# A change to a kernel

A Trainium2 kernel in Tile. Each change is traced through the code before it is run; then its result is given, and at the end why.

## The inputs

From the reference program:

~~~python
D_MODEL = 2048
BATCH = 1
SEQ = 256
DEPTH = 2
HEAD_DIM = 64
RWKV_HEADS = 12
ATTN_HEADS = 12
GMLP_GROUPS = 8
RWKV_WIDTH = RWKV_HEADS * HEAD_DIM
ATTN_WIDTH = ATTN_HEADS * HEAD_DIM
GMLP_WIDTH = GMLP_GROUPS * HEAD_DIM
MIX_WIDTH = RWKV_WIDTH + ATTN_WIDTH + GMLP_WIDTH
DECAY_LORA = 64
AICL_LORA = 64
GATE_LORA = 128
RWKV_COLS = 3 * RWKV_WIDTH + DECAY_LORA + AICL_LORA + GATE_LORA
ATTN_COLS = 3 * ATTN_WIDTH
GMLP_COLS = 2 * GMLP_WIDTH
IN_COLS = RWKV_COLS + ATTN_COLS + GMLP_COLS
DIL_PAIRS = ((128, 1), (512, 4), (2048, 16))
Q_BLOCK = 128
ROPE_THETA = 500000.0
ROT_DIM = HEAD_DIM // 4
GMLP_CHUNK = 128
D_FF = 5632
CONV_WIDTH = 3
NORM_EPS = 1e-6
GN_EPS = 1e-5
RWKV_LN_EPS = 64e-5
DECAY_SCALE = math.exp(-0.5)
NEG_INF = -1e30
kernel_name = "hybrid_rwkv7_dilated_attn_gmlp_trunk"
_drawn_inputs = setup_inputs
def setup_inputs(seed: int = 0) -> dict:
    key = jax.random.key(seed)
    keys = jax.random.split(key, 32)
    counter = [0]
    def nxt():
        kk = keys[counter[0]]
        counter[0] += 1
        return kk
    f32 = jnp.float32
    nrm = lambda shape, scale: scale * jax.random.normal(nxt(), shape, f32)
    gain = lambda shape: 1.0 + nrm(shape, 0.05)
    L, D = DEPTH, D_MODEL
    return {
        "x": jax.random.normal(nxt(), (BATCH, SEQ, D), f32),
        "positions": jnp.broadcast_to(jnp.arange(SEQ, dtype=jnp.int32), (BATCH, SEQ)),
        "norm_mix_pre": gain((L, D)),
        "norm_mix_post": gain((L, D)),
        "norm_ffn_pre": gain((L, D)),
        "norm_ffn_post": gain((L, D)),
        "w_in": nrm((L, D, IN_COLS), D ** -0.5),
        "rwkv_mu": jax.random.uniform(nxt(), (L, RWKV_COLS), f32),
        "rwkv_w0": nrm((L, RWKV_WIDTH), 1.0),
        "rwkv_w2": nrm((L, DECAY_LORA, RWKV_WIDTH), DECAY_LORA ** -0.5),
        "rwkv_a0": nrm((L, RWKV_WIDTH), 0.5),
        "rwkv_a2": nrm((L, AICL_LORA, RWKV_WIDTH), AICL_LORA ** -0.5),
        "rwkv_g2": nrm((L, GATE_LORA, RWKV_WIDTH), GATE_LORA ** -0.5),
        "rwkv_k_k": 0.85 + nrm((L, RWKV_WIDTH), 0.05),
        "rwkv_k_a": gain((L, RWKV_WIDTH)),
        "rwkv_r_k": nrm((L, RWKV_HEADS, HEAD_DIM), 0.1),
        "rwkv_ln_g": gain((L, RWKV_WIDTH)),
        "rwkv_ln_b": nrm((L, RWKV_WIDTH), 0.02),
        "attn_norm_g": gain((L, ATTN_WIDTH)),
        "gmlp_ln_g": gain((L, GMLP_WIDTH)),
        "gmlp_ln_b": nrm((L, GMLP_WIDTH), 0.02),
        "gmlp_ws": nrm((L, GMLP_GROUPS, GMLP_CHUNK, GMLP_CHUNK), GMLP_CHUNK ** -0.5),
        "gmlp_bs": 1.0 + nrm((L, GMLP_GROUPS, GMLP_CHUNK), 0.1),
        "gmlp_norm_g": gain((L, GMLP_WIDTH)),
        "w_out": nrm((L, MIX_WIDTH, D), MIX_WIDTH ** -0.5),
        "ffn_up": nrm((L, D, 2 * D_FF), D ** -0.5),
        "ffn_conv_w": nrm((L, CONV_WIDTH, 2 * D_FF), CONV_WIDTH ** -0.5),
        "ffn_conv_b": nrm((L, 2 * D_FF), 0.02),
        "ffn_down": nrm((L, D_FF, D), D_FF ** -0.5),
    }
def setup_inputs(seed=0):
    import zlib
    import numpy as np
    out = dict(_drawn_inputs(seed))
    spreads = {}
    factors = {'rwkv_k_k': 8.0, 'rwkv_ln_b': 5.201, 'gmlp_ln_g': 3.288, 'gmlp_ln_b': 8.0}
    for name, (base, spread) in spreads.items():
        noise = np.random.default_rng([zlib.crc32(name.encode()), seed]).standard_normal(out[name].shape)
        drawn = base * np.exp(spread * noise) if base else spread * noise
        out[name] = __import__('jax').numpy.asarray(drawn.astype(out[name].dtype))
    for name, factor in factors.items():
        out[name] = (out[name] * factor).astype(out[name].dtype)
    return out
~~~

## The kernel

This version passes the check below. Parts that the changes do not touch are left out, as marked.

~~~python
import math
from contextlib import ExitStack
import numpy as np
import concourse.bass as bass
import concourse.tile as tile
from concourse import mybir
from concourse._compat import with_exitstack
F32 = mybir.dt.float32
F32R = mybir.dt.float32r
F16 = mybir.dt.float16
BF16 = mybir.dt.bfloat16
I32 = mybir.dt.int32
U8 = mybir.dt.uint8
AF = mybir.ActivationFunctionType
ALU = mybir.AluOpType
AX = mybir.AxisListType
P = 128
D = 2048
S = 256
L = 2
HD = 64
RW = 768
AW = 768
GW = 512
NP = 6
RCOLS = 2560
ACOLS = 2304
GCOLS = 1024
DFF = 5632
NU = DFF // P
KT = D // P
GRP = 11
NORM_EPS = 1e-6
GN_EPS = 1e-5
LN_EPS = 64e-5
DECAY = math.exp(-0.5)
THETA = 500000.0
NEG = -1e30
OSHAPE = (128, 2, 2048)
PC = dict(npre=0, nffn=16, mu=32, a0=52, kk=58, ka=64, rk=70, an=76, gn=82, bs=86)
NPC = 94
NCV = 352
PR = dict(lng=0, lnb=768, glng=1536, glnb=2048, nmp=2560, nfp=4608)
NPR = 6656
CS = dict(ident=0, tri=128, lnc=258, ind=642, inv=644)
NCS = 652
LEVELS = [1, 2, 4, 8, 16, 32, 64]
@with_exitstack
def tile_trunk(ctx, tc, x_d, xt_d, pos_d, cst_d, lvl_d, pcol_d, pcv_d, prow_d,
               win_r, win_t, wo1, wo2, wup, wdn, w2_d, a2_d, g2_d, gws_d, out_d):
    nc = tc.nc
    V, A, G, T = nc.vector, nc.scalar, nc.gpsimd, nc.tensor
    PS = bass.MemoryType.PSUM
    NB, RB = 4, 3
    const = ctx.enter_context(tc.tile_pool(name="const", bufs=1))
    wp = ctx.enter_context(tc.tile_pool(name="wp", bufs=NB))
    sm = ctx.enter_context(tc.tile_pool(name="sm", bufs=2))
    pmm = ctx.enter_context(tc.tile_pool(name="pmm", bufs=4, space=PS))
    pmx = ctx.enter_context(tc.tile_pool(name="pmx", bufs=4, space=PS))
    ctx.enter_context(tc.manual_schedule())
    def f(ap):
        return ap.bitcast(F32)
    chunks = []
    steps = []
    live = []
    st = dict(dma=0, hi=0, lo=0, done=0)
    raws, whl, extra = {}, {}, {}
    def emit_dma(upto=1 << 30):
        while st["dma"] < min(len(chunks), st["lo"] + RB, upto):
            w = st["dma"]
            src, n = chunks[w]
            raws[w] = wp.tile([P, 1024], F32, name="raw", bufs=RB)
            nc.sync.dma_start(raws[w][:, :n], src)
            st["dma"] += 1
    def emit_hi():
        w = st["hi"]
        if w == len(chunks):
            return
        if w in extra:
            pair = extra[w]()
            if pair is None:
                return
            hi, lo = pair
        elif sum(v not in extra for v in range(st["done"], w)) < NB:
            hi = wp.tile([P, 1024], F32R, name="whi")
            lo = wp.tile([P, 1024], F32R, name="wlo")
        else:
            return
        emit_dma()
        n = chunks[w][1]
        A.copy(hi[:, :n], raws[w][:, :n])
        whl[w] = (hi, lo)
        st["hi"] += 1
    def emit_lo():
        w = st["lo"]
        if w < st["hi"]:
            n = chunks[w][1]
            hi, lo = whl[w]
            V.tensor_tensor(lo[:, :n], raws.pop(w)[:, :n], f(hi[:, :n]), op=ALU.subtract)
            st["lo"] += 1
            emit_dma()
    def weight(ahead=0):
        while st["lo"] <= st["done"] + ahead:
            emit_hi()
            emit_lo()
        return whl[st["done"] + ahead]
    def mid():
        emit_hi()
        slot()
    def weight_done():
        del whl[st["done"]]
        st["done"] += 1
        emit_lo()
    def spawn(g):
        live.append(g)
    def slot():
        for g in list(live):
            try:
                next(g)
            except StopIteration:
                live.remove(g)
    def boost():
        emit_hi()
        emit_lo()
    def drain():
        while live:
            slot()
    def step(srcs, fn):
        chunks.extend(srcs)
        steps.append(fn)
    x = const.tile([P, 2, D], F32, name="x")
    cst = const.tile([P, NCS], F32, name="cst")
    pcols = [const.tile([P, NPC], F32, name=f"pcol{l}") for l in range(L)]
    nc.scalar.dma_start(pcols[0], pcol_d[0])
    ones = const.tile([P, 1], F32, name="ones")
    V.memset(ones, 1.0)
    A.copy(const.tile([P, 1], F32, name="table"), ones)
    pos_i = const.tile([P, 2], I32, name="pos_i")
    lvl = const.tile([P, 6, P], BF16, name="lvl")
    msk = const.tile([P, 2 * P], U8, name="msk")
# ... lines 141 to 144 left out
    warm = const.tile([P, 256], BF16, name="warm")
    V.memset(warm, 0.0)
    mhalf = const.tile([P, 24], F32, name="mhalf")
    G.memset(mhalf, -0.5)
    ident_h = const.tile([P, P], F16, name="ident_h")
    sin = const.tile([P, 16], F32, name="sin")
    cos = const.tile([P, 16], F32, name="cos")
    def setup(lvl8):
# ... lines 153 to 161 left out
        pos_f = const.tile([P, 2], F32, name="pos_f")
        V.tensor_copy(pos_f, pos_i)
        ang = const.tile([P, 16], F32, name="ang")
# ... lines 165 to 168 left out
        kr = const.tile([P, 16], F32, name="kr")
        magic = 12582912.0
        for period in (2 * math.pi * 4096, 2 * math.pi):
# ... lines 172 to 175 left out
            for bits in (7, 7, 9, 0):
                if bits:
                    q = 2.0 ** (math.floor(math.log2(rest)) + 1 - bits)
                    c = math.floor(rest / q) * q
                else:
                    c = rest
                rest -= c
# ... lines 183 to 187 left out
        A.activation(cos, ang, AF.Sin, scale=0.5)
        yield
        V.tensor_tensor(cos, cos, cos, op=ALU.mult)
        V.tensor_scalar(cos, cos, -2.0, 1.0, op0=ALU.mult, op1=ALU.add)
    def rsqrt(out, ssq, scale, eps):
        n = ssq.shape[-1]
        t = sm.tile([P, 24], F32, name="rs_t")
        V.tensor_scalar(t[:, :n], ssq, scale, eps, op0=ALU.mult, op1=ALU.add)
        G.tensor_tensor(out, t[:, :n], mhalf[:, :n], op=ALU.pow)
    def sumsq(src, acc, n, junk=None):
        if junk is None:
            junk = pmx.tile([P, 512], F32, name="junk", tag="mx")[:, :n]
        A.activation(junk, src, AF.Square, accum_out=acc)
    def t_block(src, gain):
        ps = pmx.tile([P, S], F32, name="ps_t", tag="mx")
        for i in range(2):
            T.transpose(ps[:, i * P:(i + 1) * P], src(i), ident)
        ah = const.tile([P, S], F32R, name="act_hi", bufs=KT)
        al = const.tile([P, S], F32R, name="act_lo", bufs=KT)
        if gain is None:
            A.copy(ah, ps)
            V.tensor_tensor(al, ps, f(ah), op=ALU.subtract)
        else:
            A.activation(ah, ps, AF.Copy, scale=gain)
            V.scalar_tensor_tensor(al, ps, gain, f(ah), op0=ALU.mult, op1=ALU.subtract)
        return ah, al
    def big(n, name):
        return sm.tile([P, 2, ACOLS], F32, name=name, tag="big", bufs=1)[:, :, :n]
    rows_bc = {}
    ready = dict(banks=0)
    def take(n):
        while ready["banks"] + n > 4:
            slot()
        ready["banks"] += n
    def column(o, l):
        return pcols[l][:, o:o + 1]
    def split_hi(act, src, gain):
        ah = const.tile([P, S], F32R, name="act_hi", bufs=KT)
        al = const.tile([P, S], F32R, name="act_lo", bufs=KT)
        A.activation(ah, src, AF.Copy, scale=gain)
        act.append((ah, al))
    def split_lo(act, kt, src, gain):
        ah, al = act[kt]
        V.scalar_tensor_tensor(al, src, gain, f(ah), op0=ALU.mult, op1=ALU.subtract)
    def keep_warm(n):
        ps = pmx.tile([P, 256], F32, name="ps_w0", tag="mx")
        for _ in range(2 * n):
            T.matmul(ps, warm[:, :P], warm, start=True, stop=True)
    def refresh(yg, yl, rs, c, i, on_dve=True, out=False):
        cc = slice(c * 512, (c + 1) * 512)
        y = yg[:, i, cc] if c < 3 else yl[i]
        if on_dve:
            V.scalar_tensor_tensor(x[:, i, cc], y, rs[i], x[:, i, cc], op0=ALU.mult, op1=ALU.add)
        else:
            A.activation(y, y, AF.Copy, scale=rs[i])
            G.tensor_tensor(x[:, i, cc], x[:, i, cc], y, op=ALU.add)
        if out:
            nc.sync.dma_start(out_d[:, i, cc], x[:, i, cc])
    class Wave:
        def __init__(self, tiles, act):
            self.tiles, self.act = tiles, act
            self.base = st["done"]
            self.outs = [t[1]() for t in tiles]
        def part(self, kts, high):
            for kt in kts:
                for e in range(2):
                    hi, lo = weight(self.base + (e if kt < 8 else 2 + e) - st["done"])
                    c = slice(kt % 8 * P, (kt % 8 + 1) * P)
                    ah, al = self.act[kt]
                    if high:
                        T.matmul(self.outs[e], hi[:, c], ah, start=kt == 0, stop=False)
                        T.matmul(self.outs[e], lo[:, c], ah, start=False, stop=False)
                    else:
                        T.matmul(self.outs[e], hi[:, c], al, start=False, stop=kt == 15)
        def done(self):
            for t, ps in zip(self.tiles, self.outs):
                t[2](ps)
    def wave_chunks(tiles, post_in):
        if hasattr(post_in, "room"):
            for q in post_in.rooms:
                extra[len(chunks) + q] = lambda q=q: post_in.room(q)
        chunks.extend((t[0][:, h * 1024:(h + 1) * 1024], 1024) for h in range(2) for t in tiles)
    def rows_of(ss, wait=4):
        tot = ss
        if len(ss.shape) == 3:
            tot = sm.tile([P, 2], F32, name="sst")
            V.tensor_reduce(tot, ss, axis=AX.X, op=ALU.add)
        rstd = sm.tile([P, 2], F32, name="rstd")
        rsqrt(rstd, tot, 1.0 / D, NORM_EPS)
        def row():
            for _ in range(wait):
                yield
            ps = pmx.tile([P, S], F32, name="ps_b1", tag="mx")
            for i in range(2):
                T.transpose(ps[:, i * P:(i + 1) * P], rstd[:, i:i + 1].to_broadcast([P, P]), ident)
            bc = sm.tile([P, S], F32, name="bc", bufs=1)
            A.copy(bc, ps)
            rows_bc["rstd"], rows_bc["bc"] = rstd, bc
        spawn(row())
    def stat(ss, c, junk):
        for i in range(2):
            cc = slice(c * 512, (c + 1) * 512)
            sumsq(x[:, i, cc], ss[:, i, c:c + 1], 512, junk[:, i, cc])
    def opening(gain0, act, tiles):
        xt = sm.tile([P, KT, S], F32, name="xt", tag="big", bufs=1)
        def load(c):
            nc.sync.dma_start(xt[:, 4 * c:4 * c + 4], xt_d[:, 4 * c:4 * c + 4])
# ... lines 295 to 302 left out
        keep_warm(16)
        wave = Wave(tiles, act)
        for c in range(4):
            kts = range(4 * c, 4 * c + 4)
            for kt in kts:
                split_hi(act, xt[:, kt], column(PC[gain0] + kt, 0))
            for kt in kts:
                split_lo(act, kt, xt[:, kt], column(PC[gain0] + kt, 0))
            G.tensor_tensor(q[:, c], q[:, c], q[:, c], op=ALU.mult)
            wave.part(kts, True)
# ... lines 313 to 321 left out
        def stats():
# ... lines 323 to 330 left out
            ss = pmx.tile([P, 2], F32, name="ps_ss", tag="mx")
            for i in range(2):
                T.matmul(ss[:, i:i + 1], q[:, 0, i * P:(i + 1) * P], ones, start=True, stop=True)
            rows_of(ss, 2)
            lvl8 = sm.tile([P, 8 * P], F32, name="lvl8", tag="big", bufs=1)
            nc.gpsimd.dma_start(lvl8, lvl_d)
# ... lines 337 to 339 left out
            for c in range(4):
                for _ in range(12):
                    yield
                nc.scalar.dma_start(x[:, :, c * 512:(c + 1) * 512], x_d[:, :, c * 512:(c + 1) * 512])
        spawn(stats())
        wave.done()
    def boundary(l, gain0, act, post, tiles):
        if post is None:
            return opening(gain0, act, tiles)
        rows_bc.clear()
        yg, yl, rs, (early, stats), close = post
        ss = sm.tile([P, 2, 4], F32, name="ss")
        banks = {}
        def update(c, i, on_dve=True):
            if i or c not in early:
                refresh(yg, yl, rs, c, i, on_dve)
        def tr(g, i):
            if i == 0:
                banks[g] = pmm.tile([P, 2, S], F32, name="ps_t", tag="mm")
            for q in range(2):
                kt = 2 * g + q
                T.transpose(banks[g][:, q, i * P:(i + 1) * P], x[:, i, kt * P:(kt + 1) * P], ident)
        def his(g, g_):
            for kt in range(2 * g, 2 * g_ + 2):
                split_hi(act, banks[kt // 2][:, kt % 2], column(PC[gain0] + kt, l))
        def los(g, g_):
            for kt in range(2 * g, 2 * g_ + 2):
                split_lo(act, kt, banks[kt // 2][:, kt % 2], column(PC[gain0] + kt, l))
        wave = Wave(tiles, act)
        stats[1]()
        keep_warm(10)
        update(0, 0)
        update(2, 0, False)
        update(3, 0, False)
        tr(0, 0)
        tr(1, 0)
        update(0, 1)
        update(2, 1, False)
        tr(0, 1)
        tr(1, 1)
        his(0, 1)
        update(1, 0)
        update(1, 1)
        los(0, 1)
        emit_lo()
# ... lines 385 to 389 left out
        his(2, 3)
        update(3, 1)
        los(2, 3)
        wave.part(range(2, 4), True)
# ... lines 394 to 412 left out
        emit_lo()
        stat(ss, 0, yg)
        wave.part(range(10, 12), True)
        wave.part(range(8, 12), False)
        stat(ss, 1, yg)
        emit_hi()
        wave.part(range(12, 16), True)
        wave.part(range(12, 16), False)
        emit_lo()
        stat(ss, 2, yg)
        stat(ss, 3, yg)
        weight_done()
        emit_hi()
        weight_done()
        rows_of(ss)
        wave.done()
        close()
    def final(post):
        yg, yl, rs, (early, stats), close = post
        stats[1]()
        for c in (1, 2, 3, 0):
            refresh(yg, yl, rs, c, 1, c > 0, True)
        close()
    def ws_step(src, act, out, after):
        def fn():
            ps = out()
            for h in range(2):
                hi, lo = weight()
                for k in range(8):
                    kt = h * 8 + k
                    c = slice(k * P, (k + 1) * P)
                    ah, al = act[kt]
                    T.matmul(ps, hi[:, c], ah, start=kt == 0, stop=False)
                    T.matmul(ps, hi[:, c], al, start=False, stop=False)
                    T.matmul(ps, lo[:, c], ah, start=False, stop=kt == 15)
                    if k == 3:
                        mid()
                weight_done()
                if h == 0:
                    slot()
            after(ps)
            slot()
        step([(src[:, h * 1024:(h + 1) * 1024], 1024) for h in range(2)], fn)
    def as_steps(src, off, act, k0, nk, n, after, tail=0, more=False, late=0, hold=False):
        box = {}
        blocks = [(0, slice(0, n)), (1, slice(0, n))]
        if tail:
            blocks[1:] = [(1, slice(0, n // 2)), (1, slice(n // 2, n))]
        per = 1024 // n
        ds_ = [0] * (nk % per > 0) + list(range(nk % per, nk, per))
        def mm(i, sub, hi, lo, k, kt):
            ah, al = act[k0 + kt]
            ps = box["ps"][i, sub.start]
            c = slice(k * n + sub.start, k * n + sub.stop)
            t = slice(i * P, (i + 1) * P)
            T.matmul(ps, ah[:, t], hi[:, c], start=kt == 0, stop=False)
            T.matmul(ps, ah[:, t], lo[:, c], start=False, stop=False)
            T.matmul(ps, al[:, t], hi[:, c], start=False, stop=kt == nk - 1)
        def alloc():
            take(late)
            box["ps"] = {(i, sub.start): pmm.tile([P, 512], F32, name="ps_as", tag="mm")[:, :sub.stop - sub.start]
                         for i, sub in blocks}
        def chunk(d, m):
            def fn():
                if d == 0:
                    alloc()
                hi, lo = weight()
                for k in range(m):
                    for i, sub in blocks:
                        mm(i, sub, hi, lo, k, d + k)
                    if k == (m - 1) // 2:
                        mid()
                del whl[st["done"]]
                st["done"] += 1
                held = hold and d + m == nk - tail * per
                if d + m == nk:
                    if more and not held:
                        emit_hi()
                    for i, sub in blocks:
                        after(i, box["ps"][i, 0])
                if not held:
                    emit_lo()
                    if more:
# ... lines 496 to 498 left out
        def last():
            group = parts[-tail:]
            if tail == len(parts):
                alloc()
            ws = [weight(q) for q in range(tail)]
            for i, sub in blocks:
                for w, (d, m) in zip(ws, group):
                    for k in range(m):
                        mm(i, sub, *w, k, d + k)
                after(i, box["ps"][i, sub.start], sub)
            for _ in group:
                del whl[st["done"]]
                st["done"] += 1
        parts = [(d, nk % per if n_ == 0 and nk % per else per) for n_, d in enumerate(ds_)]
        res = [([(src[:, off + d * n: off + (d + m) * n], m * n)], chunk(d, m)) for d, m in parts]
        if tail:
            res[-tail:] = [(sum((r[0] for r in res[-tail:]), []), last)]
        return res
    def add(items):
        for srcs, fn in items:
            step(srcs, fn)
    def mixing(l, post_in):
        pcol = pcols[l]
        env = {}
        act, yact = [], []
        es = ExitStack()
        pair_done = [False] * NP
        stage = [0] * NP
        def col(nm, j=0):
            return pcol[:, PC[nm] + j:PC[nm] + j + 1]
        def tmp(nm, shape, bufs=2, dt=F32, tag=None):
            return env["mp"].tile(shape, dt, name=nm, tag=tag or nm, bufs=bufs)
        def rows(t, nm, *ap):
            nc.gpsimd.dma_start(t, bass.AP(tensor=prow_d.tensor, offset=prow_d.offset + l * NPR + nm,
                                           ap=[[0, P], *ap]))
            return t
        def start():
            boundary(l, "npre", act, post_in(), first)
            mp = env["mp"] = es.enter_context(tc.tile_pool(name=f"mp{l}", bufs=1))
            w2 = env["w2"] = mp.tile([P, 1024], F32, name="w2")
            queue = nc.scalar if l == 0 else nc.gpsimd
            queue.dma_start(w2[:65, :RW], w2_d[l])
            a2 = env["a2"] = mp.tile([P, 1024], F32, name="a2")[:, :RW]
            queue.dma_start(a2[64:128], a2_d[l])
            g2 = env["g2"] = mp.tile([P, RW], F32, name="g2")
            queue.dma_start(g2, g2_d[l])
            omm = env["omm"] = mp.tile([P, 20], F32, name="omm")
            G.tensor_scalar(omm, pcol[:, PC["mu"]:PC["mu"] + 20], -1.0, 1.0, op0=ALU.mult, op1=ALU.add)
            hka = env["hka"] = mp.tile([P, 2, NP], F32, name="hka")
            G.tensor_scalar(hka[:, 0], pcol[:, PC["ka"]:PC["ka"] + NP], 0.5, None, op0=ALU.mult)
            G.tensor_scalar(hka[:, 1], pcol[:, PC["ka"]:PC["ka"] + NP], -0.5, 1.0, op0=ALU.mult, op1=ALU.add)
            ha0 = env["ha0"] = mp.tile([P, NP], F32, name="ha0")
            G.tensor_scalar(ha0, pcol[:, PC["a0"]:PC["a0"] + NP], 0.5, None, op0=ALU.mult)
            rki = env["rki"] = mp.tile([P, NP, 2], F32, name="rki")
            G.tensor_tensor(rki, ind[:, None, :].to_broadcast([P, NP, 2]),
                            pcol[:, PC["rk"]:PC["rk"] + NP, None].to_broadcast([P, NP, 2]), op=ALU.mult)
            env["wa"] = mp.tile([P, S], F32, name="wa")
            env["glo"] = mp.tile([P, S], F32, name="glo")
            env["sig"] = mp.tile([P, 2, RW], F32, name="sig")
            env["vt"] = mp.tile([P, 2, RW], F32, name="vt")
            env["bon"] = mp.tile([P, 2, 12], F32, name="bon")
            spl = mp.tile([P, D], F32R, name="spl", tag="rows")
# ... lines 561 to 563 left out
            for nm, nb, shape in (("St", 2, [P, 2, HD]), ("A", 1, [P, 4, P]), ("Aqb", 2, [P, 4, P]),
                                  ("Aak", 2, [P, 4, P]), ("Aqk", 2, [P, 4, P])):
                for b in range(nb):
                    t = mp.tile(shape, F32, name=f"{nm}{b}", tag=nm, bufs=nb)
                    G.memset(t, 0.0)
                    env[nm, b] = t
        def shifted(ps, t, out, done, counted):
            while "bc" not in rows_bc or env.get("shifts", 0) == 2:
                yield
            env["shifts"] = env.get("shifts", 0) + 1
            o = out()
            while o is None:
                yield
                o = out()
            p = tmp("p", [P, S])
            V.tensor_tensor(p, ps, rows_bc["bc"], op=ALU.mult)
            ready["banks"] -= counted
            yield
            A.activation(o, p, AF.Copy, scale=env["omm"][:, t:t + 1])
            yield
            V.scalar_tensor_tensor(o[:, 1:], p[:, :S - 1], col("mu", t), o[:, 1:], op0=ALU.mult, op1=ALU.add)
            env["shifts"] -= 1
            if done is not None:
                yield
                yield from done()
        def rw(t, out, done=None, pool=None):
            def alloc():
                if pool is None:
                    take(1)
                return (pool or pmm).tile([P, 512], F32, name="ps_r", tag="mx" if pool else "mm")[:, :S]
            return (win_r[l, t], alloc,
                    lambda ps: spawn(shifted(ps, t, out, done, pool is None)))
        def rw_tile(t, out, done=None):
            src, alloc, after = rw(t, out, done)
            ws_step(src, act, alloc, after)
        def lora_w():
            for _ in range(4 * l):
                yield
            lora1 = tmp("lora1", [P, S], tag="kk")[:65]
# ... lines 603 to 606 left out
            for i in range(2):
                for h in range(2):
                    ps = pmx.tile([P, 384], F32, name="ps_w", tag="mx")
# ... lines 610 to 615 left out
        def lora_g():
            glo = env["glo"]
            A.activation(glo, glo, AF.Tanh, scale=0.5)
            V.tensor_scalar(glo, glo, 0.5, 0.5, op0=ALU.mult, op1=ALU.add)
            yield
        def bc4(m):
            return m[:, None, :].to_broadcast([P, 4, P])
        def bc2(m):
            return m[:, None, :].to_broadcast([P, 2, P])
        mst, min_ = msk[:, 0:P], msk[:, P:2 * P]
        krv = {}
        def pair(j):
            k, r, v = krv[j]
            sig, vt, Y, wa, a2 = env["sig"], env["vt"], env["sig"], env["wa"], env["a2"]
            jc = slice(j * P, (j + 1) * P)
            while not (env.get("sig_ok") and ready.get("tables")) or (j > 0 and stage[j - 1] < 1):
                yield
            cs = pmx.tile([P, 2, 256], F32, name="ps_c", tag="mx")
            for c in range(2):
                T.matmul(cs[:, c, :129], sig[:, c, jc], tri, start=True, stop=True)
            EL = tmp("EL", [P, 2, 129])
            EN = tmp("EN", [P, 2, 129])
# ... lines 638 to 644 left out
            pa = pmx.tile([P, S], F32, name="ps_a", tag="mx")
            T.matmul(pa, a2[64:128, jc], wa[64:128], start=True, stop=True)
            pn = pmx.tile([P, 2, 2], F32, name="ps_n", tag="mx")
# ... lines 648 to 660 left out
            rb = tmp("rb", [P, 2, 2, HD], 3, tag="t")
            V.tensor_copy(rb, rn.rearrange("p (a b) -> p a b", a=2)[:, :, :, None].to_broadcast([P, 2, 2, HD]))
            yield
            pb = pmx.tile([P, S], F32, name="ps_b", tag="mx")
            for c in range(2):
                T.transpose(pb[:, c * P:(c + 1) * P], rb[:, c].rearrange("p a b -> p (a b)"), ident)
            pv = pmx.tile([P, 2, P], F32, name="ps_v", tag="mx")
            for c in range(2):
                T.transpose(pv[:, c], v[:, c * P:(c + 1) * P], ident)
            V.tensor_tensor(kk, kk, pb, op=ALU.mult)
            A.copy(vt[:, :, jc], pv)
            rk = tmp("rk", [P, S], 3, tag="t")
            G.tensor_tensor(rk, r, kp, op=ALU.mult)
            yield
            AR = tmp("AR", [P, 2, 2, P])
# ... lines 676 to 682 left out
            prk = pmx.tile([P, 2, 2], F32, name="ps_rk", tag="mx")
# ... lines 684 to 690 left out
            ARf = AR.rearrange("p c q t -> p c (q t)")
            while j > 0 and stage[j - 1] < 1.5:
                yield
            def high(src):
                for h in range(2):
                    A.copy(Sp[hs[h], h], src[hs[h]])
            def low(src):
                for h in range(2):
                    V.tensor_tensor(Sp[hs[1 - h], h], src[hs[h]], f(Sp[hs[h], h]), op=ALU.subtract)
            def products(ps):
                for h in range(2):
                    for c in range(2):
                        T.matmul(ps[h][:, c], Sp[:, h, c], Mv[:, h, c], start=True, stop=False)
                        T.matmul(ps[h][:, c], Sp[hs[h], h, c], Lo[hs[h], c], start=False, stop=True)
# ... lines 705 to 721 left out
            ps1 = [pmx.tile([P, 2, 2 * P], F32, name="ps_1", tag="mx") for _ in range(2)]
# ... lines 723 to 732 left out
            X = tmp("X", [P, 4, P], 2, F16)
            M = tmp("M", [P, 4, P], 3, F16, "MQ")
# ... lines 735 to 738 left out
            pk = pmx.tile([P, 2, P], F32, name="ps_k", tag="mx")
# ... lines 740 to 744 left out
            ps3 = [pmx.tile([P, 2, 2 * P], F32, name="ps_3", tag="mx") for _ in range(2)]
# ... lines 746 to 750 left out
            px = pmx.tile([P, 4, P], F32, name="ps_x", tag="mx")
# ... lines 752 to 754 left out
            M = tmp("M", [P, 4, P], 3, F16, "MQ")
# ... lines 756 to 758 left out
            def empty():
                q = tmp("Q", [P, 4, P], 3, F16, "MQ")
                G.memset(q, 0.0)
                return q
            Qn = empty()
            for b in range(1, 6):
                nb = LEVELS[b]
                def half(t, e, u=slice(0, 4)):
                    v = t[:, u].rearrange("p u (n e b) -> p u n e b", e=2, b=nb)[:, :, :, e]
                    return v.rearrange("p u n b -> p (u n) b")
                def unit(ps, u):
                    return ps[:, u:u + 1].rearrange("p u (n b) -> p (u n) b", b=nb)
                def whole(ps):
                    return ps.rearrange("p u (n b) -> p (u n) b", b=nb)
                pq = pmx.tile([P, 4, HD], F32, name="ps_q", tag="mx")
                Q = Qn
# ... lines 775 to 777 left out
                if b < 5:
                    M = tmp("M", [P, 4, P], 3, F16, "MQ")
                    V.tensor_tensor(M, Ah, bc4(lvl[:, b + 1]), op=ALU.mult)
                yield
                pd = pmx.tile([P, 2, 4, HD], F32, name="ps_dx", tag="mx")
# ... lines 783 to 792 left out
            pq = pmx.tile([P, 4, P], F32, name="ps_q", tag="mx")
            for u in range(4):
                T.matmul(pq[dn, u, up], Ah[up, u, dn], X[up, u, up], start=True, stop=True)
            Q = tmp("Q", [P, 4, P], 3, F16, "MQ")
            A.copy(Q[dn, :, up], pq[dn, :, up])
            yield
            pd = pmx.tile([P, 4, P], F32, name="ps_dx", tag="mx")
# ... lines 800 to 805 left out
            px = pmx.tile([P, 4, P], F32, name="ps_x2", tag="mx")
# ... lines 807 to 814 left out
            R = tmp("R", [P, 4, P], 3, F16, "MQ")
# ... lines 816 to 818 left out
            px = pmx.tile([P, 4, P], F32, name="ps_x3", tag="mx")
# ... lines 820 to 822 left out
            for c in range(2):
                vs = [vt[:, c, j * P + h * HD: j * P + (h + 1) * HD] for h in range(2)]
                pr = pmx.tile([P, 2, HD], F32, name="ps_rr", tag="mx")
# ... lines 826 to 828 left out
                if c:
                    ps = pmx.tile([P, 2, 2, HD], F32, name="ps_r2", tag="mx")
# ... lines 831 to 838 left out
                pu = pmx.tile([P, 2, HD], F32, name="ps_u", tag="mx")
                for h in range(2):
                    T.matmul(pu[:, h], Xf[:, 2 * h + c], Rr[:, h], start=True, stop=True)
                U = tmp("U", [P, 2, HD])
                A.mul(U, pu, -1.0)
                yield
                py = pmx.tile([P, 2, HD], F32, name="ps_y", tag="mx")
# ... lines 846 to 848 left out
                if c == 0:
                    pst = pmx.tile([P, 2, HD], F32, name="ps_s", tag="mx")
# ... lines 851 to 864 left out
        def rwkv_post(hf):
# ... lines 866 to 869 left out
            Y4 = Yh.rearrange("p c (h d) -> p c h d", d=HD)
            def bc(ap):
                return ap.rearrange("p (c h) -> p c h", c=2)[:, :, :, None].to_broadcast([P, 2, 6, HD])
            mu = tmp("gmu", [P, 12])
# ... lines 874 to 882 left out
            sqs = [pmx.tile([P, 512], F32, name="gsq", tag="mx")[:, :384] for i in range(2)]
# ... lines 884 to 901 left out
            for i in range(2):
                yield
                ps = pmx.tile([P, 384], F32, name="ps_g", tag="mx")
# ... lines 905 to 929 left out
        def attention():
# ... lines 931 to 937 left out
            def head_pair(j):
                qT = tmp("qT", [P, 2, S], tag="AR")
                pss = [pmx.tile([P, S], F32, name="ps_qt", tag="mx") for _ in range(2)]
# ... lines 941 to 946 left out
                ps = [pmx.tile([P, 3, P], F32, name="ps_sc", tag="mx") for _ in range(2)]
# ... lines 948 to 969 left out
                for h in range(2):
                    pt = pmx.tile([P, 3, P], F32, name="ps_pt", tag="mx")
# ... lines 972 to 977 left out
                po = pmx.tile([P, 2, 2, HD], F32, name="ps_o", tag="mx")
# ... lines 979 to 1015 left out
        def gmlp():
# ... lines 1017 to 1022 left out
            v4 = vv.rearrange("p c (g d) -> p c g d", d=HD)
            def bc(ap):
                return ap.rearrange("p (c h) -> p c h", c=2)[:, :, :, None].to_broadcast([P, 2, 8, HD])
            def rb_(nm):
                o = dict(glng=0, glnb=GW)[nm]
                return prow[:, o:o + GW]
# ... lines 1029 to 1035 left out
            sqs = [pmx.tile([P, 512], F32, name="gsq2", tag="mx") for i in range(2)]
# ... lines 1037 to 1052 left out
            for b in range(2):
                ps = pmx.tile([P, 4, 2, HD], F32, name="ps_gm", tag="mx")
# ... lines 1055 to 1111 left out
        def outk(j, which):
            def out():
                if (j >= 2 and not pair_done[j - 2]) or len(krv.get(j, [])) < which:
                    return None
                krv.setdefault(j, []).append(tmp("krv"[which], [P, S]))
                return krv[j][-1]
            return out
        SP_ = 4
# ... lines 1120 to 1128 left out
        def pre1():
            while not all(pair_done):
                slot()
            while not env.get("post", None) and not (env.get(("post", 0)) and env.get(("post", 1))):
                slot()
            Y = env["sig"]
            for j in range(NP):
                yact.append(t_block(lambda i: Y[:, i, j * P:(j + 1) * P], None))
        def pre1b():
            while not env.get("attn"):
                slot()
            for j in range(NP):
                yact.append(t_block(lambda i: env["o"][j // 2][:, i, j % 2 * P:(j % 2 + 1) * P], col("an", j)))
            env["yacc"] = big(D, "yacc")
        def pre2():
            while not env.get("gmlp"):
                slot()
            for j in range(4):
                yact.append(t_block(lambda i: env["zu"][i][:, j * P:(j + 1) * P], col("gn", j)))
            env["gated"] = True
            env["grow"] = rows(tmp("gmp", [P, D], 1, tag="rows"), PR["nmp"], [1, D])
            env["ssq"] = sm.tile([P, 2, 5], F32, name="ssq", bufs=1)
            env["spare"] = lambda: tmp("yl", [P, 512], tag="Aqb")
        def evac1(n):
            def after(i, ps):
                A.copy(env["yacc"][:, i, n * 512:(n + 1) * 512], ps)
            return after
        step([], pre1)
# ... lines 1157 to 1160 left out
        def get(nm):
            return lambda: env[nm]
        for n in range(4):
            add(as_steps(wo2[l], n * 2048, yact, 12, 4, 512, evac_last(n, get("yacc"), get("ssq"), get("grow"), env, ()),
                         tail=2 * (n == 3), more=n >= 1, hold=n == 2))
        def room(q):
            if not env.get("gated"):
                return None
            if q == 1:
                return [tmp("xw", [P, 1024], dt=F32R, bufs=1, tag=t) for t in ("w2", "a2")]
            return [tmp("xw", [P, 2 * RW], dt=F32R, bufs=1, tag=t)[:, :1024] for t in ("sig", "vt")]
        def finish():
            drain()
            return env["yacc"], env["yl"], env["rs"], env["fin"], es.close
        finish.room, finish.rooms = room, (1, 2)
        return finish
    def evac_last(n, yacc, ssq, grow, env, early, out=False):
        def after(i, ps, sub=slice(0, 512)):
            c = slice(n * 512 + sub.start, n * 512 + sub.stop)
            q = n + (sub.start > 0)
            ya, ss = yacc()[:, i, c], ssq()[:, i]
            V.tensor_tensor(ya, ya, ps, op=ALU.add)
            sumsq(ya, ss[:, q:q + 1], sub.stop - sub.start)
            if n < 3:
                G.tensor_tensor(ya, ya, grow()[:, c], op=ALU.mult)
                return
            if q == 3 + i:
                yl = env["spare"]()
                env.setdefault("yl", []).append(yl)
                c = slice(n * 512, (n + 1) * 512)
                (V if early or i else G).tensor_tensor(yl, yacc()[:, i, c], grow()[:, c], op=ALU.mult)
            if i == 0:
                head = env["head"] = sm.tile([P, 2], F32, name="head")
                V.tensor_reduce(head, ssq()[:, :, :3], axis=AX.X, op=ALU.add)
                V.tensor_scalar(head, head, D * NORM_EPS, None, op0=ALU.add)
            head = env["head"][:, i:i + 1]
            if q == 3 and i == 1 and not early:
                env["fin"][1][0]()
            if q == 4:
                V.tensor_tensor(head, head, ss[:, 3:4], op=ALU.add)
            if q == 3 + i:
                rs = sm.tile([P, 1], F32, name=f"rstd2_{i}")
                env.setdefault("rs", []).append(rs)
                def stats():
                    t = sm.tile([P, 24], F32, name="rs_t")[:, :1]
                    V.tensor_scalar(t, ss[:, q:q + 1], head, 1.0 / D, op0=ALU.add, op1=ALU.mult)
                    G.tensor_tensor(rs, t, mhalf[:, :1], op=ALU.pow)
                env.setdefault("fin", (early, []))[1].append(stats)
                if i == 0:
                    if early:
                        stats()
                    else:
                        emit_lo()
                    emit_hi()
# ... lines 1215 to 1217 left out
    def ffn(l, post_in):
        pcol = pcols[l]
        env = {}
        act = []
        es = ExitStack()
        ng = NU // GRP
        groups = {}
        def cw(tap, t):
            return env["pcv"][:, tap * 88 + t:tap * 88 + t + 1]
        def cb(t):
            return cw(3, t)
        def start():
            boundary(l, "nffn", act, post_in(), first)
            fp = env["fp"] = es.enter_context(tc.tile_pool(name=f"fp{l}", bufs=1))
            env["pcv"] = fp.tile([P, NCV], F32, name="pcv")
            nc.gpsimd.dma_start(env["pcv"], pcv_d[l])
            env["grow"] = fp.tile([P, D], F32, name="growf")
            nc.gpsimd.dma_start(env["grow"], bass.AP(tensor=prow_d.tensor,
                                                     offset=prow_d.offset + l * NPR + PR["nfp"],
                                                     ap=[[0, P], [1, D]]))
            env["yacc"] = big(D, "yaccf")
            env["ssq"] = sm.tile([P, 2, 5], F32, name="ssq", bufs=1)
            env["spare"] = lambda: fp.tile([P, 512], F32, name="yl", tag="pu", bufs=2)
        def conv(u, ps):
            g, q = divmod(u, GRP)
            fp = env["fp"]
            if q == 0:
                groups[g] = [fp.tile([P, GRP, S], F32R, name=n, bufs=2) for n in ("hh", "hl")]
            hh, hl = groups[g]
            while "bc" not in rows_bc:
                yield
            p = fp.tile([P, 2, S], F32, name="pu", bufs=2)
            if isinstance(ps, list):
                for e in range(2):
                    V.tensor_tensor(p[:, e], ps[e], rows_bc["bc"], op=ALU.mult)
            else:
                V.tensor_tensor(p, ps, rows_bc["bc"][:, None, :].to_broadcast([P, 2, S]), op=ALU.mult)
            yield
            cv = []
            for e in range(2):
                c = fp.tile([P, S], F32, name=f"cv{e}", bufs=2)
                A.activation(c, p[:, e], AF.Identity, bias=cb(e * NU + u), scale=cw(2, e * NU + u))
                cv.append(c)
            yield
            for e in range(2):
                t = e * NU + u
                c = cv[e]
                V.scalar_tensor_tensor(c[:, 1:], p[:, e, :S - 1], cw(1, t), c[:, 1:], op0=ALU.mult, op1=ALU.add)
                V.scalar_tensor_tensor(c[:, 2:], p[:, e, :S - 2], cw(0, t), c[:, 2:], op0=ALU.mult, op1=ALU.add)
                if e == 0:
                    yield
            A.activation(cv[0], cv[0], AF.Gelu_apprx_tanh)
            yield
            G.tensor_tensor(cv[1], cv[0], cv[1], op=ALU.mult)
            yield
            A.copy(hh[:, q], cv[1])
            yield
            G.tensor_tensor(hl[:, q], cv[1], f(hh[:, q]), op=ALU.subtract)
        def unit(u):
            box = {}
            def alloc():
                box["ps"] = pmx.tile([P, 2, S], F32, name="ps_up", tag="mx")
                return box["ps"][:, 0]
            return [(wup[l, 2 * u], alloc, lambda ps: None),
                    (wup[l, 2 * u + 1], lambda: box["ps"][:, 1], lambda ps: spawn(conv(u, box["ps"])))]
        def up(g):
            for q in range(1 if g == 0 else 0, GRP):
                for src, alloc, after in unit(g * GRP + q):
                    ws_step(src, act, alloc, after)
        pss = []
        def alloc0():
            pss.append(pmx.tile([P, 2, S], F32, name="ps_up", tag="mx")[:, 0])
            return pss[-1]
        first = [(wup[l, 0], alloc0, lambda ps: None), (wup[l, 1], alloc0, lambda ps: spawn(conv(0, pss)))]
        wave_chunks(first, post_in)
        steps.append(start)
        def down(g):
            hk = []
            def pre():
                if g == ng - 1:
                    drain()
                hh, hl = groups[g]
                hk.extend((hh[:, k], hl[:, k]) for k in range(GRP))
            step([], pre)
            for n in range(4):
                def after(i, ps, n=n):
                    ya = env["yacc"][:, i, n * 512:(n + 1) * 512]
                    if g == 0:
                        A.copy(ya, ps)
                    else:
                        V.tensor_tensor(ya, ya, ps, op=ALU.add)
                if g == ng - 1:
                    after = evac_last(n, lambda: env["yacc"], lambda: env["ssq"], lambda: env["grow"], env,
                                      (0, 2) if l < L - 1 else (0, 1, 2, 3), l == L - 1)
                add(as_steps(wdn[l], (g * 4 + n) * GRP * 512, hk, 0, GRP, 512, after,
                             tail=(g == ng - 1 and n == 3) * (3 if l < L - 1 else 4), more=g == ng - 1 and n >= 2))
        up(0)
        for g in range(ng):
# ... lines 1316 to 1318 left out
        def room(q):
            return [env["fp"].tile([P, 1024], F32R, name=n, bufs=3) for n in ("xhi", "xlo")] if "fp" in env else None
        def finish():
            drain()
            return env["yacc"], env["yl"], env["rs"], env["fin"], es.close
        finish.room, finish.rooms = room, (0, 1, 2)
        return finish
    post = lambda: None
    close = []
    for l in range(L):
        fin = mixing(l, post)
        post = ffn(l, fin)
    step([], lambda: final(post()))
    for fn in steps:
        fn()
# ... lines 1334 to 1356 left out
def layout(inp):
# ... lines 1358 to 1360 left out
    r["x"] = np.ascontiguousarray(g["x"].reshape(2, P, D).transpose(1, 0, 2))
    r["xt"] = np.ascontiguousarray(g["x"].reshape(S, KT, P).transpose(2, 1, 0))
    r["pos"] = np.ascontiguousarray(g["positions"].reshape(2, P).T)
    r["cst"], r["lvl"] = shape_constants()
    def cols(a):
        return a.reshape(a.shape[0], -1, P).transpose(0, 2, 1)
    c0 = 3 * RW
    order = np.concatenate([np.arange(c0, c0 + 128), np.arange(c0 + 128, c0 + 256), np.arange(RW, 2 * RW),
                            np.arange(0, RW), np.arange(2 * RW, 3 * RW)])
    conv = g["ffn_conv_w"]
    r["pcol"] = np.ascontiguousarray(np.concatenate(
        [cols(g["norm_mix_pre"]), cols(g["norm_ffn_pre"]), cols(g["rwkv_mu"][:, order]), cols(g["rwkv_a0"]),
         cols(g["rwkv_k_k"]), cols(g["rwkv_k_a"]), cols(g["rwkv_r_k"].reshape(L, RW)), cols(g["attn_norm_g"]),
         cols(g["gmlp_norm_g"]), g["gmlp_bs"].transpose(0, 2, 1)], axis=2))
    r["pcv"] = np.ascontiguousarray(np.concatenate(
        [cols(conv[:, 0]), cols(conv[:, 1]), cols(conv[:, 2]), cols(g["ffn_conv_b"])], axis=2))
    r["prow"] = np.ascontiguousarray(np.concatenate(
        [g["rwkv_ln_g"], g["rwkv_ln_b"], g["gmlp_ln_g"], g["gmlp_ln_b"], g["norm_mix_post"], g["norm_ffn_post"]], 1))
    def ws(w):
        n = w.shape[2] // P
        return np.ascontiguousarray(w.reshape(L, KT, P, n, P).transpose(0, 3, 2, 1, 4)).reshape(L, n, P, KT * P)
    def kt_block(w):
        return w.reshape(L, -1, P, w.shape[2]).transpose(0, 2, 1, 3).reshape(L, P, -1)
    w = g["w_in"]
    r["win_r"] = ws(w[:, :, order])
# ... lines 1386 to 1401 left out
_ORDER = ["x", "xt", "pos", "cst", "lvl", "pcol", "pcv", "prow", "win_r", "win_t", "wo1", "wo2", "wup", "wdn",
          "w2", "a2", "g2", "gws"]
def kernel(**inputs):
# ... lines 1405 to 1409 left out
    for name in _ORDER:
        a = np.ascontiguousarray(r[name])
        arrays[f"in_{name}_dram"] = a
        args.append(nc.dram_tensor(f"in_{name}_dram", a.shape, mybir.dt.from_np(a.dtype), kind="ExternalInput").ap())
    args.append(nc.dram_tensor("out_0_dram", OSHAPE, F32, kind="ExternalOutput").ap())
# ... lines 1415 to 1419 left out
~~~

## The check

Each version is built for the chip and then run in the instruction-level simulator with its race detector on. The run must end, and the outputs must be finite and agree with the reference within bounds. A version can fail by a data race, a semaphore race, a deadlock, NaN or inf, wrong values, a read of memory that it has not written, or a refusal by the build. The simulator fills memory that was never written with NaN and refuses most reads of bytes that still belong to an earlier tile. Tile gives a tile its slot at its first write; tiles of one tag take their slots in the order in which the code first writes them, while other ready work may be reordered; a deadlock over slots is found when the kernel is built.

## Change 1, to the kernel above

~~~diff
--- before.py
+++ after.py
@@ -198,12 +198,17 @@
         if junk is None:
             junk = pmx.tile([P, 512], F32, name="junk", tag="mx")[:, :n]
         A.activation(junk, src, AF.Square, accum_out=acc)
+    both = {}
+    def act_tile():
+        t = const.tile([P, 2 * S], F32R, name="act", bufs=KT)
+        ah, al = t[:, :S], t[:, S:]
+        both[id(ah)] = t, ah
+        return ah, al
     def t_block(src, gain):
         ps = pmx.tile([P, S], F32, name="ps_t", tag="mx")
         for i in range(2):
             T.transpose(ps[:, i * P:(i + 1) * P], src(i), ident)
-        ah = const.tile([P, S], F32R, name="act_hi", bufs=KT)
-        al = const.tile([P, S], F32R, name="act_lo", bufs=KT)
+        ah, al = act_tile()
         if gain is None:
             A.copy(ah, ps)
             V.tensor_tensor(al, ps, f(ah), op=ALU.subtract)
@@ -222,8 +227,7 @@
     def column(o, l):
         return pcols[l][:, o:o + 1]
     def split_hi(act, src, gain):
-        ah = const.tile([P, S], F32R, name="act_hi", bufs=KT)
-        al = const.tile([P, S], F32R, name="act_lo", bufs=KT)
+        ah, al = act_tile()
         A.activation(ah, src, AF.Copy, scale=gain)
         act.append((ah, al))
     def split_lo(act, kt, src, gain):
@@ -247,7 +251,7 @@
         def __init__(self, tiles, act):
             self.tiles, self.act = tiles, act
             self.base = st["done"]
-            self.outs = [t[1]() for t in tiles]
+            self.outs = [t[1]()[:, :S] for t in tiles]
         def part(self, kts, high):
             for kt in kts:
                 for e in range(2):
@@ -267,7 +271,7 @@
             for q in post_in.rooms:
                 extra[len(chunks) + q] = lambda q=q: post_in.room(q)
         chunks.extend((t[0][:, h * 1024:(h + 1) * 1024], 1024) for h in range(2) for t in tiles)
-    def rows_of(ss, wait=4):
+    def rows_of(ss, wait=4, pool=None):
         tot = ss
         if len(ss.shape) == 3:
             tot = sm.tile([P, 2], F32, name="sst")
@@ -277,7 +281,7 @@
         def row():
             for _ in range(wait):
                 yield
-            ps = pmx.tile([P, S], F32, name="ps_b1", tag="mx")
+            ps = (pool or pmx).tile([P, S], F32, name="ps_b1", tag="mm" if pool else "mx")
             for i in range(2):
                 T.transpose(ps[:, i * P:(i + 1) * P], rstd[:, i:i + 1].to_broadcast([P, P]), ident)
             bc = sm.tile([P, S], F32, name="bc", bufs=1)
@@ -424,7 +428,7 @@
         weight_done()
         emit_hi()
         weight_done()
-        rows_of(ss)
+        rows_of(ss, pool=pmm if gain0 == "nffn" else None)
         wave.done()
         close()
     def final(post):
@@ -442,9 +446,8 @@
                     kt = h * 8 + k
                     c = slice(k * P, (k + 1) * P)
                     ah, al = act[kt]
-                    T.matmul(ps, hi[:, c], ah, start=kt == 0, stop=False)
-                    T.matmul(ps, hi[:, c], al, start=False, stop=False)
-                    T.matmul(ps, lo[:, c], ah, start=False, stop=kt == 15)
+                    T.matmul(ps, hi[:, c], both[id(ah)][0], start=kt == 0, stop=False)
+                    T.matmul(ps[:, S:], lo[:, c], ah, start=False, stop=kt == 15)
                     if k == 3:
                         mid()
                 weight_done()
@@ -576,7 +579,12 @@
                 yield
                 o = out()
             p = tmp("p", [P, S])
-            V.tensor_tensor(p, ps, rows_bc["bc"], op=ALU.mult)
+            if ps.shape[-1] > S:
+                A.copy(p, ps[:, S:])
+                V.tensor_tensor(p, p, ps[:, :S], op=ALU.add)
+                V.tensor_tensor(p, p, rows_bc["bc"], op=ALU.mult)
+            else:
+                V.tensor_tensor(p, ps, rows_bc["bc"], op=ALU.mult)
             ready["banks"] -= counted
             yield
             A.activation(o, p, AF.Copy, scale=env["omm"][:, t:t + 1])
@@ -590,7 +598,7 @@
             def alloc():
                 if pool is None:
                     take(1)
-                return (pool or pmm).tile([P, 512], F32, name="ps_r", tag="mx" if pool else "mm")[:, :S]
+                return (pool or pmm).tile([P, 512], F32, name="ps_r", tag="mx" if pool else "mm")
             return (win_r[l, t], alloc,
                     lambda ps: spawn(shifted(ps, t, out, done, pool is None)))
         def rw_tile(t, out, done=None):
@@ -1251,7 +1259,13 @@
                 for e in range(2):
                     V.tensor_tensor(p[:, e], ps[e], rows_bc["bc"], op=ALU.mult)
             else:
-                V.tensor_tensor(p, ps, rows_bc["bc"][:, None, :].to_broadcast([P, 2, S]), op=ALU.mult)
+                for e in range(2):
+                    A.copy(p[:, e], ps[e][:, S:])
+                    V.tensor_tensor(p[:, e], p[:, e], ps[e][:, :S], op=ALU.add)
+                    while e == 0 and "done" not in ps:
+                        yield
+                yield
+                V.tensor_tensor(p, p, rows_bc["bc"][:, None, :].to_broadcast([P, 2, S]), op=ALU.mult)
             yield
             cv = []
             for e in range(2):
@@ -1275,18 +1289,18 @@
             G.tensor_tensor(hl[:, q], cv[1], f(hh[:, q]), op=ALU.subtract)
         def unit(u):
             box = {}
-            def alloc():
-                box["ps"] = pmx.tile([P, 2, S], F32, name="ps_up", tag="mx")
-                return box["ps"][:, 0]
-            return [(wup[l, 2 * u], alloc, lambda ps: None),
-                    (wup[l, 2 * u + 1], lambda: box["ps"][:, 1], lambda ps: spawn(conv(u, box["ps"])))]
+            def alloc(e):
+                box[e] = pmx.tile([P, 512], F32, name="ps_up", tag="mx")
+                return box[e]
+            return [(wup[l, 2 * u], lambda: alloc(0), lambda ps: spawn(conv(u, box))),
+                    (wup[l, 2 * u + 1], lambda: alloc(1), lambda ps: box.update(done=True))]
         def up(g):
             for q in range(1 if g == 0 else 0, GRP):
                 for src, alloc, after in unit(g * GRP + q):
                     ws_step(src, act, alloc, after)
         pss = []
         def alloc0():
-            pss.append(pmx.tile([P, 2, S], F32, name="ps_up", tag="mx")[:, 0])
+            pss.append(pmx.tile([P, 512], F32, name="ps_up", tag="mx")[:, :S])
             return pss[-1]
         first = [(wup[l, 0], alloc0, lambda ps: None), (wup[l, 1], alloc0, lambda ps: spawn(conv(0, pss)))]
         wave_chunks(first, post_in)
~~~

### Trace

1. Hunks, in the diff's order.
 - `act_tile` is new. One F32R tile `[P, 512]`, const tag `act`, KT=16 slots, split into `ah` (columns 0-255) and `al` (256-511), and recorded in `both` by `id(ah)`.
 - `t_block` and `split_hi` take their pairs from `act_tile`.
 - `Wave.outs` slices each output to `[:, :S]`.
 - `rows_of` gains `pool`. The row's `ps_b1` goes to pmm tag `mm` when the boundary is `nffn`.
 - `ws_step`: three matmuls per kt become two, the first 512 columns wide.
 - `shifted`: adds the two halves when `ps` is wider than S. `rw`'s alloc returns the full `[P, 512]`.
 - `conv`: dict input, ACT copy plus DVE add, and a wait for `done`. `unit`: one pmx bank per tile, conv spawned after the first tile. `alloc0`: `[P, 512]` cut to S.

2. Space of `act`. Before: two tags × 16 × 1 KiB = 32 KiB per partition. After: 16 × 2 KiB = 32 KiB. There is no growth.

3. Can `both[id(ah)]` return the wrong tile? An id may be reused once its object dies, but `both[id(ah)] = t, ah` keeps `ah` alive. `act.append((ah, al))` stores the same object, and `ws_step` unpacks it with `ah, al = act[kt]`. The `act` lists passed to `ws_step` are filled by `split_hi`. The hunk ends without a KeyError: `hk` in `down`, which has no entry in `both`, goes only to `as_steps`.

4. Is all of `t` written before the wide matmul reads it? `split_hi` writes columns 0-255 and `split_lo` writes `al`. The wave's low parts, such as `wave.part(range(12, 16), False)`, already read `al` of each kt before the step returns, so every `los` precedes the first `ws_step`. Parts of `opening` and `boundary` are left out, but printed `opening` splits both halves of all four kts per c. No unwritten half appears.

5. Slots of `act`: can joining the lifetimes close a cycle? Allocation order is 16 for mixing's `act`, then `yact` at 6+6+4=16, then 16 for FFN's `act`. `pre1`'s first t_block needs act tile 0 released; its readers are the projection steps, all emitted earlier. FFN's tile 0 takes `yact` 0's slot, whose readers are `as_steps` matmuls emitted before `start`. Each wait points backward in emission. The hi-before-lo order inside a group of kts is also harmless, since `split_lo` never allocates.

6. Matmul arithmetic, kt=0, 7, 15. kt=0: `T.matmul(ps, hi[:, c], both[id(ah)][0], start=kt == 0, ...)` clears the bank and overwrites columns 0-511 with hi·ah | hi·al. Then `ps[:, S:]` with `start=False` adds lo·ah to the right half, whose bits are set. kt=7 adds everywhere. kt=15 adds, then ends with `stop=True` on the right half only. Left = Σhi·ah; right = Σ(hi·al + lo·ah). Their sum is the old value. Output is 512 fp32 = 2 KiB, exactly one bank; moving width 512 is allowed.

7. Does the left half's missing `stop` hurt? The Trainium skill's PSUM page says `last_mm` behaves the same as flag 0 and that a synchronised read in mid-group is permitted. The values are complete. Whether the simulator insists on a stop per column is not stated; this remains a small residue.

8. Widths at the consumers. `Wave` slices `rw`'s `[P, 512]` to 256, so `shifted` takes its `else` branch for wave tiles. Later `rw_tile`s pass 512 and take the new branch. `A.copy(p, ps[:, S:])` reads PSUM on ScalarE; `V.tensor_tensor(p, p, ps[:, :S], ...)` has one PSUM input, as VectorE requires. The add reads `p`, so it is ordered after the copy, and the two engines do not read the bank together. `ready["banks"] -= counted` still follows the last PSUM read. The list of `first` in mixing lies in unprinted lines; the `Wave` slice covers any allocator.

9. `conv` control flow. Unit 1: tile e=0 ends with `after(ps)`, which spawns `conv(1, box)`, then `slot()`. Each `ws_step` runs four slots: mid, end of half 0, mid, end. `box[1]` is set when e=1's step begins, and `done` is set by its `after`. In `conv`, `while e == 0 and "done" not in ps: yield` blocks between e=0 and e=1, so `ps[1]` is read only after e=1's last matmul is emitted. Could `drain` spin forever? Every unit's second step is emitted before `pre` of the last `down`, so `done` exists.

10. pmx banks around the FFN boundary, four slots. Wave: two `alloc0` banks; `keep_warm` takes and releases a third. Unit 1 e=0 takes one and e=1 another: all four are held. The row would have been a fifth holder, so where does it go? `rows_of(ss, pool=pmm ...)` with tag `mm`. With `wait=4`, the row yields on slots 1-4 (unit 1 e=0) and emits its transposes at slot 5, the first mid of e=1. In that same slot `conv(0)`, next in `live`, sees `bc` and reads both `pss` banks; `conv(1)` copies and adds `ps[0]`. Unit 2 e=0 asks for a bank only after slot 8, when three of the four have had their readers emitted. No forward wait.

11. pmm for that row: are its four slots free? `tr` allocates banks 0..7, each read by `his`/`los` before `rows_of`. The row's tile is next, read by `A.copy(bc, ps)`. `down(0)` allocates only afterwards. `take` does not count this tile, but mixing's projections are over and `down` uses `late=0`.

12. Middle units. `conv(u)` reads `box[0]` in the last slot of tile e=0 and `box[1]` in the last slot of e=1. So at most about two banks are pending while PE fills the next; four suffice.

13. `pu`, two buffers. conv(1): slot 5 e=0 half, 8 e=1 half, 9 multiply, 10 Identity, 11-12 the taps, where `p` is last read. conv(2) first writes its `p` at slot 12, into conv(0)'s slot, which finished its taps at slot 8. conv(3) writes at slot 20, into conv(1)'s, done at 12. No inversion. `yl` shares the tag, but only after `drain`.

14. Late writes of `hh`/`hl`. A conv now finishes one slot later than before relative to its second tile. `down(g)` for earlier g reads `groups[g]`; the loop's lines are partly left out, but `pre` drains only at `g == ng - 1`, which fits `up(g+1)` coming before `down(g)`. Group 2's `hh` is first written well into `up(2)`. This is not decided by a printed line but is little altered.

15. The in-place `V.tensor_tensor(p, p, rows_bc["bc"]...)` is all SBUF, starts at partition 0, and has both halves written. The list branch for `pss` is unchanged, with `[:, :S]` slices.

16. Weighing. No printed line shows a race, a cycle, an unwritten read, an illegal operand or a wrong sum. The riskiest new access is the pmx occupancy of four during unit 1, closed by moving `ps_b1` to pmm and by conv(0) reading its banks at slot 5. Next is the left half read without its own stop, closed on the chip by the flag having no effect. The forecast is a pass.

Verdict before the run: it passes the check (chance of passing: 85 in 100).

### Result

The version passed the check. It also gave the right result on a Trainium2 chip.

## Why change 1 passed

A near version deadlocked:

~~~text
DeadlockException: Deadlock detected!
Tile ps_b1_5698 (needed by I-5699, InstMatmult from kernel.py::286) is waiting for a slot of tag 'mx' of pool 'pmx' (bufs=4); all of that tag's slots are held by ps_up_5367, ps_up_5368, ps_up_5639, ps_up_5686.
Tile raw_5718 (needed by I-5719, InstDMACopy from kernel.py::73) is waiting for a slot of tag 'raw' (without tag= or offset=, a tile's tag is its name) of pool 'wp' (bufs=3); all of that tag's slots are held by raw_5621, raw_5662, raw_5684.
If the tiles on a line above must be live at the same time, raise bufs= for their tag or give some of them another tag.
  line 1429, in kernel: with tile.TileContext(nc) as tc:
~~~

From that version to this one:

~~~diff
--- before.py
+++ after.py
@@ -272,5 +272,5 @@
                 extra[len(chunks) + q] = lambda q=q: post_in.room(q)
         chunks.extend((t[0][:, h * 1024:(h + 1) * 1024], 1024) for h in range(2) for t in tiles)
-    def rows_of(ss, wait=4):
+    def rows_of(ss, wait=4, pool=None):
         tot = ss
         if len(ss.shape) == 3:
@@ -282,5 +282,5 @@
             for _ in range(wait):
                 yield
-            ps = pmx.tile([P, S], F32, name="ps_b1", tag="mx")
+            ps = (pool or pmx).tile([P, S], F32, name="ps_b1", tag="mm" if pool else "mx")
             for i in range(2):
                 T.transpose(ps[:, i * P:(i + 1) * P], rstd[:, i:i + 1].to_broadcast([P, P]), ident)
@@ -429,5 +429,5 @@
         emit_hi()
         weight_done()
-        rows_of(ss)
+        rows_of(ss, pool=pmm if gain0 == "nffn" else None)
         wave.done()
         close()
~~~

The riskiest place is the opening of the FFN. `alloc0` fills two of the four `pmx` banks, and with one bank per tile, unit 1 fills the other two. Their readers all sit in `conv` behind `while "bc" not in rows_bc: yield`, so none is emitted until the row has transposed `rstd`. The row yields through the four slots of unit 1's first `ws_step` and writes `ps_b1` at the fifth, after the second tile's bank is taken.

The near version put that tile in `pmx`. Its message shows exactly this: `ps_b1_5698` waits for tag `mx`, held by `ps_up_5367`, `ps_up_5368`, `ps_up_5639` and `ps_up_5686`, likely the two `alloc0` tiles and unit 1's two. The stalled `raw_5718` is likely a consequence, since the weight stream cannot advance.

Here `rows_of(ss, pool=pmm if gain0 == "nffn" else None)` sends the row to tag `mm`, whose transpose banks have had their readers emitted by then. `bc` is written, the convs read their banks, and `pmx` drains. The old `unit` held both halves in one bank, leaving a fourth for the row. The rule is in the message: a tile whose tag's slots are all held waits.

The trace in hindsight. Step 10 decided it: it counted the four held banks, placed the row's transposes at slot 5, and named the move to `mm`; the message confirms that count.

One false count stands in step 10: "three of the four have had their readers emitted". By the end of slot 8 it is four: `conv(0)` reads both `pss` banks and `conv(1)` its first bank at slot 5, and its second at slot 8, as step 13 itself lists.

The pass settles step 7's doubt for the simulator: a left half without its own `stop` is accepted; the chip run also gave the right result.

Steps 4, 5, 11 and 14 rest partly on left-out lines: `opening` and `boundary`, the projection steps, the middle `his`/`los` calls, and the loop over `down`. Step 9's order of units before the last `down` does too.

To carry over. When a change gives each of two outputs its own PSUM bank, count the banks held at the moment the tile that unblocks their readers is first written. If they fill the tag of that tile and all of their readers wait for it, the kernel deadlocks; a slot elsewhere for that tile is one cure.
